# A change to a kernel

A Trainium2 kernel in raw Bass. Each change is traced through the code before it is run; then its result is given, and at the end why.

## The inputs

From the reference program:

~~~python
D_MODEL = 1024
BATCH = 1
SEQ = 512
DEPTH = 1
CHUNK = 64
Q_BLOCK = 128
NORM_EPS = 1e-6
MLA_HEADS = 8
MLA_Q_RANK = 384
MLA_KV_RANK = 256
MLA_NOPE = 64
MLA_ROPE = 32
MLA_QK_DIM = MLA_NOPE + MLA_ROPE
MLA_V = 64
ROPE_THETA = 10000.0
FOX_HEADS = 8
FOX_HEAD_DIM = 64
FOX_WIDTH = FOX_HEADS * FOX_HEAD_DIM
SSM_HEADS = 16
SSM_HEAD_DIM = 64
SSM_INNER = SSM_HEADS * SSM_HEAD_DIM
SSM_GROUPS = 2
SSM_STATE = 128
SSM_CONV = 4
SSM_XBC = SSM_INNER + 2 * SSM_GROUPS * SSM_STATE
D_FF = 2816
FFN_CONV = 3
N_BRANCH = 3
MLA_OUT = MLA_HEADS * MLA_V
MLA_IN = MLA_Q_RANK + MLA_KV_RANK + MLA_ROPE
FOX_IN = 3 * FOX_WIDTH + FOX_HEADS
SSM_IN = SSM_INNER + SSM_XBC + SSM_HEADS
GATE_IN = N_BRANCH * D_MODEL
D_IN = MLA_IN + FOX_IN + SSM_IN + GATE_IN
PLE_DIM = 256
BRANCH_WIDTH = D_MODEL // 2
N_BRANCH_2 = 4
SG_BLOCK = 128
SG_GROUPS = 4
SG_WIDTH = BRANCH_WIDTH
GLA_HEADS = 4
GLA_DK = 64
GLA_DV = BRANCH_WIDTH // GLA_HEADS
GLA_RANK = 16
GLA_TAU = 16.0
ATT_HEADS = 8
ATT_BAND = 9
def setup_inputs(seed=0):
    out = dict(first_inputs(seed))
    for name, value in second_inputs(seed + 1).items():
        if name != "x":
            out[name + "_2"] = value
    return out
def setup_inputs(seed=0):
    import zlib
    import numpy as np
    out = dict(_drawn_inputs(seed))
    spreads = {}
    factors = {'norm_mix_g': 3.041,
     'b_gate': 8.0,
     'mla_q_norm_g': 8.0,
     'mla_kv_norm_g': 8.0,
     'mla_q_gain': 8.0,
     'mla_k_gain': 8.0,
     'fox_q_gain': 8.0,
     'fox_k_gain': 8.0,
     'ssm_conv_b': 22.78,
     'ssm_D': 180.979,
     'ssm_norm_g': 20.242,
     'norm_ffn_g': 3.566,
     'ffn_conv_b': 7.219,
     'sg_ln_g_2': 42.073,
     'sg_ln_b_2': 172.765,
     'gla_b_a_2': 5.881,
     'gla_norm_g_2': 37.459,
     'conv_dw_b_2': 19.132,
     'conv_ln_g_2': 145.233,
     'conv_ln_b_2': 200.0,
     'b_gate_2': 29.6,
     'norm3_g_2': 200.0,
     'b_ple_gate_2': 200.0,
     'norm1_g_2': 2.783,
     'sg_b_2': 29.363,
     'gla_w_a2_2': 3.502,
     'att_rel_bias_2': 24.466,
     'norm2_g_2': 8.0,
     'p_2': 8.0,
     'w_ple_gate_2': 8.0,
     'w_ple_2': 8.0}
    for name, (base, spread) in spreads.items():
        noise = np.random.default_rng([zlib.crc32(name.encode()), seed]).standard_normal(out[name].shape)
        drawn = base * np.exp(spread * noise) if base else spread * noise
        out[name] = __import__('jax').numpy.asarray(drawn.astype(out[name].dtype))
    for name, factor in factors.items():
        out[name] = (out[name] * factor).astype(out[name].dtype)
    return out
~~~

## The kernel

This version passes the check below. Parts that the changes do not touch are left out, as marked.

~~~python
from contextlib import ExitStack
import numpy as np
import concourse.bass as bass
from concourse import mybir
F32 = mybir.dt.float32
F32R = mybir.dt.float32r
I32 = mybir.dt.int32
ALU = mybir.AluOpType
ACT = mybir.ActivationFunctionType
AX = mybir.AxisListType.X
P = 128
EPS = 1e-6
# ... lines 13 to 17 left out
def build(nc, A, out):
    S, DM = A["x"].shape[1:]
    NT = S // P
    KT = DM // P
    ROPE = 32
    NOPE = 64
    DQ = NOPE + ROPE
    HEADS = 8
    HD = 64
    SH = A["ssm_D"].shape[1]
    QR = A["mla_w_uq"].shape[1]
    KVR = A["mla_w_ukv"].shape[1]
    DFF = A["ffn_w_down"].shape[1]
    FT = DFF // P
    FA = FT // 2 + 1
    RING = 3
# ... lines 34 to 39 stand in the diff
            return ctx.enter_context(nc.sbuf_tensor(name, shape, dt))
# ... lines 41 to 46 stand in the diff
        with ExitStack() as again:
            WL = again.enter_context(nc.sbuf_tensor("WL", [P, RING, SLAB], F32R))
        W = sb("W", [P, RING, SLAB])
# ... lines 50 to 54 left out
        ident = sb("ident", [P, P])
        ones = sb("ones", [P, P])
        mask = sb("mask", [P, S])
        tri = sb("tri", [P, P])
        stat = sb("stat", [P, 64])
        stat2 = sb("stat2", [P, 64])
# ... lines 61 to 70 left out
        hb = sb("hb", [P, 8])
# ... lines 72 to 77 left out
        def at(off, *shape, area=None):
            n = int(np.prod(shape))
            v = (arena if area is None else area)[:, off:off + n]
            if len(shape) == 1:
                return v
            names = "abcd"[:len(shape)]
            return v.rearrange(f"p ({' '.join(names)}) -> p {' '.join(names)}",
                               **{c: s for c, s in zip(names, shape)})
        def bc(ap, shape):
            return ap.to_broadcast(shape)
        pe_done = sem("pe_done")
# ... lines 89 to 98 left out
        consts = sem("consts")
        rows_zero = sem("rows_zero")
        first_params_in = sem("first_params_in")
# ... lines 102 to 107 stand in the diff
        dve_chain = sem("dve_chain")
        pool_chain = sem("pool_chain")
        var_ready = sem("var_ready")
# ... lines 111 to 116 stand in the diff
        head_squares = sem("head_squares")
        dve_taps = sem("dve_taps")
        pool_taps = sem("pool_taps")
# ... lines 120 to 123 left out
        heads_ready = sem("heads_ready")
        probs_ready = sem("probs_ready")
        soft_ready = sem("soft_ready")
        f_ready = sem("f_ready")
# ... lines 128 to 213 left out
        GLU, CONV = 23040, 6144
        first_params = [p for p in place if p[1] < P]
        slab_of = {}
        def use(eng, name):
            eng.wait_ge(pe_done, R[name] + 1)
            return ps[R[name] % NB]
        def freed(ins, name):
            ins.then_inc(bank_free[R[name] % NB], 1)
        def taken(eng, name):
            eng.wait_ge(bank_free[R[name] % NB], R[name] // NB + 1)
# ... lines 224 to 228 left out
        def _(pe):
            parts = [0]
            def bank(name):
                r = len(R)
                R[name] = r
                slab_of[name] = len(slabs) - 1
                if r >= NB:
                    pe.wait_ge(bank_free[r % NB], r // NB)
                return ps[r % NB]
            def slab(kt, cols, *pieces):
                i = len(slabs)
                slabs.append((kt, cols, pieces))
                release.append(None)
                pe.wait_ge(slab_lo, i + 1)
                return [w[:, i % RING, 0:kt * cols].rearrange("p (k n) -> p k n", k=kt) for w in (WH, WL)]
            def slab_read():
                release[-1] = (pe_done, len(R))
# ... lines 246 to 252 left out
            def gemm_f(name, w, kt, c0, tiles, src, n0=0):
                for c in range(tiles):
                    b = bank((name, n0 + c))
                    for k in range(kt):
                        sl = slice(c0 + c * P, c0 + (c + 1) * P)
                        mm = product(b[:, :], [x[:, k, sl] for x in w], src(k), k == 0, k == kt - 1)
                    mm.then_inc(pe_done, 1)
            def gemm_t(name, w, kt, c0, n, src, half=0):
                for t in range(NT):
                    b = bank((name, t, half))
                    for k in range(kt):
                        mm = product(b[:, 0:n], src(k, t), [x[:, k, c0:c0 + n] for x in w], k == 0, k == kt - 1)
                    mm.then_inc(pe_done, 1)
            def gemm_t_long(name, full, c0, src, half=0, k0=0, kn=None):
                kn = KT if kn is None else kn
                banks = [bank((name, t, half)) for t in range(NT)]
                starts = list(range(kn % 4 - 4 if kn % 4 else 0, kn, 4))
                for ks in starts:
                    kt = ks + 4 - max(ks, 0)
                    ks = max(ks, 0)
                    w = slab(kt, 512, full[:, k0 + ks:k0 + ks + kt, c0:c0 + 512])
                    last_slab = ks + kt == kn
                    for t in range(NT):
                        for k in range(kt):
                            mm = product(banks[t][:, :], src(ks + k, t), [x[:, k, :] for x in w],
                                         ks + k == 0, last_slab and k == kt - 1)
                        if last_slab:
                            mm.then_inc(pe_done, 1)
                    if not last_slab:
                        mm.then_inc(slab_part, 1)
                        parts[0] += 1
                        release[-1] = (slab_part, parts[0])
                for t in range(NT):
                    slab_of[name, t, half] = len(slabs) - 1
                slab_read()
# ... lines 288 to 292 left out
            def hn(k):
                normed(k)
                return HH[:, k, :], HL[:, k, :]
            def hnt(k, t):
# ... lines 297 to 300 left out
            def win(c0, c1, name="w_in"):
                return A[name][0, :, c0:c1].rearrange("(k p) n -> p k n", p=P)
            def norm(tag, n):
                banks = [bank((tag, k)) for k in range(KT)]
                for t in range(NT):
                    pe.wait_ge(xn_ready, NT * n + t + 1)
                    for k in range(KT):
                        tr = pe.transpose(banks[k][:, t * P:(t + 1) * P],
                                          at(XN, NT, DM)[:, t, k * P:(k + 1) * P], ident[:, :])
# ... lines 310 to 316 stand in the diff
                    if s < N:
                        h, t = divmod(s, NT)
                        b = bank((tag, "S", s))
                        n = (t + 1) * P
                        if s == 0:
# ... lines 322 to 327 stand in the diff
                        b = bank((tag, "PT", i))
                        if i == 0:
                            keep_clock(b, KEEP["weights"])
                        pe.wait_ge(probs_ready, base + i + 1)
                        for kb in range(t + 1):
                            tr = pe.transpose(b[:, kb * P:(kb + 1) * P], p[:, i % 4, kb * P:(kb + 1) * P],
                                              ident[:, :])
                        tr.then_inc(pe_done, 1)
                    i = s - LAG_O
                    if 0 <= i < N:
# ... lines 338 to 340 left out
                        for kb in range(t + 1):
                            mm = pe.matmul(b[:, 0:HD], pts[:, i % 3, kb * P:(kb + 1) * P],
                                           v[:, kb, h * HD:(h + 1) * HD], start=(kb == 0), stop=(kb == t))
                        mm.then_inc(pe_done, 1)
                taken(pe, (tag, "O", N - 1))
                for k in range(4):
                    b = bank((tag, "OT", k))
                    for t in range(NT):
                        tr = pe.transpose(b[:, t * P:(t + 1) * P], o[:, t, k * P:(k + 1) * P], ident[:, :])
                    tr.then_inc(pe_done, 1)
            def turn_heads(tag, which, src, d):
                for h in range(HEADS):
                    b = bank((tag, which, h))
                    for t in range(NT):
                        tr = pe.transpose(b[0:d, t * P:(t + 1) * P], src[:, t, h, 0:d], ident[:, :])
                    tr.then_inc(pe_done, 1)
            def pe_init():
                pe.wait_ge(consts, 1)
                pe.wait_ge(first_params_in, 16 * len(first_params))
                pe.transpose(bank(("par", 0))[:, 0:P], rows[:, 0, :], ident[:, :]).then_inc(pe_done, 1)
            def pe_mla():
# ... lines 362 to 369 left out
                for i in range(1, NPAR):
                    b = bank(("par", i))
                    pe.transpose(b[:, 0:P], rows[:, i, :], ident[:, :]).then_inc(pe_done, 1)
                sq = at(15360, 5, S)
                cg = pair(2048, 5)
                taken(pe, ("c", 5))
                b = bank("kr")
                for t in range(NT):
                    tr = pe.transpose(b[:, t * ROPE:(t + 1) * ROPE], at(1024, S)[0:ROPE, t * P:(t + 1) * P],
                                      ident[0:ROPE, 0:ROPE])
# ... lines 380 to 390 stand in the diff
                    gemm_t("uq", w, 3, 0, 384, lambda k, t: [c[:, k, t * P:(t + 1) * P] for c in cg], half)
                    slab_read()
                w = slab(2, HEADS * P, A["mla_w_ukv"][0].rearrange("(k p) n -> p k n", p=P))
# ... lines 394 to 430 stand in the diff
                    w = slab(KT, 256, win(2216 + 256 * q, 2472 + 256 * q))
                    gemm_t("z", w, KT, 0, 256, hnt, q)
                    slab_read()
                def turn_conv(c):
# ... lines 435 to 437 left out
                    for t in range(NT):
                        tr = pe.transpose(b[:, t * P:(t + 1) * P], src[:, t * P:(t + 1) * P], ident[:, :])
                    tr.then_inc(pe_done, 1)
# ... lines 441 to 455 left out
                SS = at(19456, S)
                b = bank("ss")
                pe.wait_ge(ssm_rows, 3)
                for t in range(NT):
                    tr = pe.transpose(b[:, t * P:(t + 1) * P], SS[:, t * P:(t + 1) * P], ident[:, :])
                tr.then_inc(pe_done, 1)
                b = bank("cdec")
                EB = at(22536, NT, P)
                for t in range(NT):
                    mm = pe.matmul(b[:, t * SH:(t + 1) * SH], EB[0:SH, t, :], ident[0:SH, 0:SH],
                                   start=True, stop=True)
                mm.then_inc(pe_done, 1)
# ... lines 468 to 470 left out
                def yturn(t):
                    for half in range(2):
                        b = bank(("yT", t, half))
                        pe.wait_ge(yn_ready, t + 1)
                        for k in range(4):
                            tr = pe.transpose(b[:, k * P:(k + 1) * P],
                                              at(12288, NT, DM)[:, t, (4 * half + k) * P:(4 * half + k + 1) * P],
                                              ident[:, :])
                        tr.then_inc(pe_done, 1)
                for t in range(NT):
# ... lines 481 to 483 left out
                    for g in range(2):
                        mm = pe.matmul(b[:, g * P:(g + 1) * P], BC[:, g, tok], BC[:, 2 + g, tok],
                                       start=True, stop=True)
                    mm.then_inc(pe_done, 1)
                    def arow(q):
# ... lines 489 to 493 left out
                        mm.then_inc(pe_done, 1)
                    arow(0)
                    arow(1)
                    if t > 0:
                        taken(pe, ("up", t - 1, 1))
                        for g in range(2):
                            b = bank(("yo", t, g))
                            pe.matmul(b[:, :], BC[:, 2 + g, tok], St[:, g * 512:(g + 1) * 512],
                                      start=True, stop=True).then_inc(pe_done, 1)
                    if t < NT - 1:
                        for g in range(2):
# ... lines 505 to 508 left out
                            pe.matmul(b[:, :], Bt[:, t, g * P:(g + 1) * P], xw[:, g * 512:(g + 1) * 512],
                                      start=True, stop=True).then_inc(pe_done, 1)
# ... lines 511 to 779 left out
        def _(pool):
            chain = [0]
            def link(ins):
                chain[0] += 1
                ins.then_inc(pool_chain, 1)
                pool.wait_ge(pool_chain, chain[0])
# ... lines 786 to 805 left out
            def pool_ssm():
# ... lines 807 to 809 left out
                TS = at(19968, NT, P)
# ... lines 811 to 816 left out
                for t in range(NT):
# ... lines 818 to 826 left out
                    pool.tensor_tensor(hv(x), hv(x), bc(drow[:, :].unsqueeze(2), HQ), ALU.mult).then_inc(xd_ready, 1)
# ... lines 828 to 851 left out
            def pool_band():
# ... lines 853 to 855 left out
                pool.dma_start(rel_dram, bc(at(18752, 640)[0:HEADS, :].unsqueeze(1), [HEADS, P, 640])).then_inc(rel_out, 16)
# ... lines 857 to 874 left out
        def _(act):
            chain = [0]
            roots = [0]
            made = [0]
            def split(upto):
                while made[0] < min(upto + 1, len(slabs)):
                    j = made[0]
                    n = slabs[j][0] * slabs[j][1]
                    act.wait_ge(slab_in[j % RING], 16 * loaded(j))
                    act.activation(WH[:, j % RING, 0:n], W[:, j % RING, 0:n], ACT.Copy).then_inc(slab_hi, 1)
                    made[0] += 1
            def result(name):
                split(slab_of[name] + 1)
                return use(act, name)
            def link(ins):
                chain[0] += 1
                ins.then_inc(act_chain, 1)
                act.wait_ge(act_chain, chain[0])
            def root(view):
                roots[0] += 1
                act.wait_ge(var_ready, roots[0])
                act.activation(view, view, ACT.Sqrt).then_inc(root_ready, 1)
            def act_init():
                xr = A["x"][0].rearrange("(t p) d -> p t d", p=P)
                for t in range(NT):
                    act.dma_start(X[:, t, :], xr[:, t, :]).then_inc(x_in[t], 16)
                act.wait_ge(rows_zero, 1)
                for ap, start, n in first_params:
                    act.dma_start(rows[start % P:start % P + n, start // P, 0:ap.shape[1]], ap)\
                        .then_inc(first_params_in, 16)
            def square(t):
                act.activation(at(JUNK, NT, DM)[:, t, :], X[:, t, :], ACT.Square, accum_out=stat[:, t:t + 1])\
# ... lines 907 to 912 stand in the diff
                    if tag is None:
                        act.wait_ge(x_in[t], 16)
                    else:
                        taken(act, (tag, t, 1))
                    square(t)
                if n == 0:
                    split(1)
                    taken(act, ("par", 0))
# ... lines 921 to 927 stand in the diff
                    if s < N:
                        n = (s % NT + 1) * P
# ... lines 930 to 935 stand in the diff
                        b = use(act, (tag, "PT", i))
                        if i >= 3:
                            use(act, (tag, "O", i - 3))
                        freed(act.activation(pts[:, i % 3, 0:n], b[:, 0:n], ACT.Copy), (tag, "PT", i))
                for k in range(4):
                    b = use(act, (tag, "OT", k))
                    freed(act.activation(dst[:, k, :], b[:, :], ACT.Copy), (tag, "OT", k))
            def act_turn(tag, which, dst, d, gcol):
                for h in range(HEADS):
                    b = use(act, (tag, which, h))
                    freed(act.activation(dst[0:d, h, :], b[0:d, :], ACT.Copy, scale=gq[0:d, gcol:gcol + 1]), (tag, which, h))
            def act_mla():
# ... lines 948 to 954 stand in the diff
                freed(act.activation(at(1024, S)[0:ROPE, :], b[0:ROPE, :], ACT.Copy), ("c", 5))
                split(slab_of["kr"] + 2)
                root(stat[:, 0:8])
                act.wait_ge(cos_arg, 1)
                act.activation(hb[0:SH, 5:6], hb[0:SH, 2:3], ACT.Exp)
                act.activation(cosin[:, :, :, :], cosin[:, :, :, :], ACT.Sin).then_inc(cos_done, 1)
                Q, K, V = at(7168, NT, HEADS, DQ), at(10240, NT, HEADS, DQ), at(13312, NT, HEADS, HD)
                split(slab_of["ukv", 0, 0])
                sq = at(15360, 3072).rearrange("p (t h d) -> p t h d", t=NT, h=HEADS)
                for t in range(NT):
                    taken(act, ("uq", t, 1))
                    ins = act.activation(sq[:, t], Q[:, t], ACT.Square)
                ins.then_inc(head_squares, 1)
                root(stat2[:, 0:32])
                act.wait_ge(rst_ready, 1)
                for half in range(2):
                    for t in range(NT):
# ... lines 972 to 974 left out
                        act.activation(K[:, t, hs, 0:NOPE], bv[:, :, 0:NOPE], ACT.Copy, scale=stat[:, 4 + t:5 + t])
                        freed(act.activation(V[:, t, hs, :], bv[:, :, NOPE:P], ACT.Copy, scale=stat[:, 4 + t:5 + t]), ("ukv", t, half))
                taken(act, ("ukv", NT - 1, 1))
# ... lines 978 to 988 stand in the diff
                link(act.activation(a, v, ACT.Abs))
# ... lines 990 to 1016 stand in the diff
                    for t in range(NT):
                        b = result(("z", t, q))
                        freed(act.activation(SZ[:, t, q * 256:(q + 1) * 256], b[:, 0:256], ACT.Silu), ("z", t, q))
                raw, acc, BC = at(20480, 2, 516), at(21512, 2, S), at(16384, 4, S)
                act.wait_ge(pool_zero, 2)
                def silu(c):
                    act.wait_ge(acc_ready, c + 1)
                    dst = acc[:, c % 2, :] if c < 8 else BC[:, c - 8, :]
                    act.activation(dst, acc[:, c % 2, :], ACT.Silu).then_inc(act_ready, 1)
# ... lines 1026 to 1038 left out
                SS = at(19456, S)
# ... lines 1040 to 1057 left out
                def scale(t):
                    act.wait_ge(ssm_rs, t + 1)
                    act.activation(xt[:, t, :], xt[:, t, :], ACT.Copy, scale=stat[:, t:t + 1]).then_inc(yn_ready, 1)
# ... lines 1061 to 1071 left out
            def act_gates(tag, kts, bname, sums):
# ... lines 1073 to 1075 left out
                for n, kt in enumerate(kts):
# ... lines 1077 to 1080 left out
                    for k in range(kt):
                        act.activation(ys[:, k0 + k, :], at(y0 + k * S, S), ACT.Copy).then_inc(hi_ready, 1)
                    y0 += kt * S
                    for cc in range(2):
# ... lines 1085 to 1092 left out
                        if n == len(kts) - 1:
                            for c in range(4):
# ... lines 1095 to 1097 left out
                                act.activation(mg[:, k, :], MG[:, k, :], ACT.Copy).then_inc(hi_ready, 1)
# ... lines 1099 to 1268 left out
        def _(dve):
# ... lines 1270 to 1273 left out
            def split(upto):
                while made[0] < min(upto + 1, len(slabs)):
                    j = made[0]
                    n = slabs[j][0] * slabs[j][1]
                    dve.wait_ge(slab_hi, j + 1)
                    dve.tensor_tensor(WL[:, j % RING, 0:n], W[:, j % RING, 0:n], plain(WH[:, j % RING, 0:n]),
                                      ALU.subtract).then_inc(slab_lo, 1)
                    made[0] += 1
            def result(name):
                split(slab_of[name] + 1)
                return use(dve, name)
            def copied(name):
                split(slab_of[name] + 1)
                taken(dve, name)
# ... lines 1288 to 1295 left out
            def link(ins):
                chain[0] += 1
                ins.then_inc(dve_chain, 1)
                dve.wait_ge(dve_chain, chain[0])
            def rstd(view, n):
                roots[0] += 1
                dve.tensor_scalar(view, view, 1.0 / n, EPS, ALU.mult, ALU.add).then_inc(var_ready, 1)
                dve.wait_ge(root_ready, roots[0])
                link(dve.reciprocal(view, view))
# ... lines 1305 to 1308 left out
            def dve_tables():
# ... lines 1310 to 1345 left out
                dve.tensor_scalar(hb[0:SH, 4:5], hb[0:SH, 5:6], -1.0, None, ALU.mult).then_inc(par_ready, 1)
                dve.wait_ge(par_ready, 1)
            def scaled(t, nth, dst):
                dve.wait_ge(ssq_ready, SSQ[nth] + t + 1)
# ... lines 1350 to 1355 stand in the diff
                        if half == 1:
                            scaled(t, n, at(XN, NT, DM)[:, t, :]).then_inc(xn_ready, 1)
                if tag is None:
                    taken(dve, ("par", 0))
                    for t in range(NT):
                        scaled(t, n, at(XN, NT, DM)[:, t, :]).then_inc(xn_ready, 1)
# ... lines 1362 to 1368 stand in the diff
                    if s < N:
                        t = s % NT
                        n = (t + 1) * P
                        b = use(dve, (tag, "S", s))
                        if s >= 4:
                            use(dve, (tag, "PT", s - 4))
# ... lines 1375 to 1380 stand in the diff
                        b = use(dve, (tag, "O", i))
                        dve.wait_ge(probs_ready, base + i + 1)
                        link(dve.reciprocal(rowinv[:, i:i + 1], rowsum[:, i:i + 1]))
                        freed(dve.tensor_scalar(o[:, t, h * HD:(h + 1) * HD], b[:, 0:HD], rowinv[:, i:i + 1],
                                               None, ALU.mult), (tag, "O", i))
            def head_norm(T, sq, d, col0, nth):
                Tv = T.rearrange("p t h d -> p (t h) d")[:, :, 0:d]
                sv = sq.rearrange("p (a d) -> p a d", d=d)
                st = stat2[:, col0:col0 + 32]
                dve.wait_ge(head_squares, nth)
                link(dve.tensor_reduce(st, sv, AX, ALU.add))
                rstd(st, d)
                link(dve.tensor_tensor(Tv, Tv, bc(st.unsqueeze(2), [P, 32, d]), ALU.mult))
            def rope(T, gain, tmp):
                H2 = ROPE // 2
                Tv = T.rearrange("p t h d -> p (t h) d")
# ... lines 1397 to 1408 left out
            def dve_mla():
                Q, K = at(7168, NT, HEADS, DQ), at(10240, NT, HEADS, DQ)
                ch, cl = split_at(2048, 5, S), split_at(2048 + 5 * S, 5, S)
                for i in range(5):
# ... lines 1413 to 1418 stand in the diff
                                        [P, NT, HEADS, ROPE])), "kr")
                split(slab_of["kr"] + 2)
                b = use(dve, "cstat")
# ... lines 1422 to 1425 left out
                dve.nop().then_inc(rst_ready, 1)
                dve_tables()
                Qf = at(7168, NT, HEADS * DQ)
                for half in range(2):
                    for t in range(NT):
                        b = result(("uq", t, half))
# ... lines 1432 to 1473 stand in the diff
                def take(c):
                    b = use(dve, ("xtok", c))
                    src = b[:, :].rearrange("p (t f) -> p t f", t=NT)
                    dst = xt[:, :, c * P:(c + 1) * P] if c < 8 else Bt[:, :, (c - 8) * P:(c - 7) * P]
                    freed(dve.tensor_copy(dst, src), ("xtok", c))
                for c in range(12):
# ... lines 1480 to 1486 left out
                    for j in range(1, 4):
                        ins = dve.scalar_tensor_tensor(y, r[:, j:j + S], pcol("ssm_w", 12 * j + c), y,
# ... lines 1489 to 1491 left out
                    ins.then_inc(acc_ready, 1)
                    if 2 <= c < 12:
                        take(c - 2)
                SS = at(19456, S)
                v, a = at(23552, S)[0:SH, :], at(24064, S)[0:SH, :]
                w = at(24576, S)[0:SH, :]
                EB = at(22536, NT, P)
                split(slab_of["z", 0, 2])
                dve.wait_ge(soft_ready, 2)
# ... lines 1501 to 1504 left out
                for t in range(NT):
                    tok = slice(t * P, (t + 1) * P)
                    ins = dve.tensor_tensor_scan(SS[0:SH, tok], bc(ones[0:SH, 0:1], [SH, P]), a[:, tok], 0.0,
                                                 ALU.mult, ALU.add)
                ins.then_inc(ssm_rows, 1)
# ... lines 1510 to 1515 left out
                last = dve.tensor_copy(EB[0:SH, :, :],
                                       bc(SS[96:96 + SH, :].rearrange("p (t l) -> p t l", t=NT)[:, :, P - 1:P],
                                          [SH, NT, P]))
                last.then_inc(ssm_rows, 1)
                split(slab_of["z", 0, 3] + 1)
                TS, CD = at(19968, NT, P), stat2[:, 0:NT * SH]
# ... lines 1522 to 1536 left out
                def variance(t):
# ... lines 1538 to 1540 left out
                    dve.tensor_scalar(v, v, 1.0 / DM, EPS, ALU.mult, ALU.add).then_inc(var_ready, 1)
                def reciprocal(t):
                    dve.wait_ge(root_ready, roots[0])
                    dve.reciprocal(stat[:, t:t + 1], stat[:, t:t + 1]).then_inc(ssm_rs, 1)
# ... lines 1545 to 1920 left out
    shape = inputs["x"].shape
# ... lines 1922 to 1925 left out
~~~

## The check

Each version is built for the chip and then run in the instruction-level simulator with its race detector on. The run must end, and the outputs must be finite and agree with the reference within bounds. A version can fail by a data race, a semaphore race, a deadlock, NaN or inf, wrong values, a read of memory that it has not written, or a refusal by the build. The simulator fills memory that was never written with NaN and refuses most reads of bytes that still belong to an earlier tile.

## Change 1, to the kernel above

~~~diff
--- before.py
+++ after.py
@@ -34,6 +34,8 @@
     SLAB = 256 * KT
     NB = 8
     LAG_T, LAG_O = 3, 5
+    FK_AT, FT_AT, FV_AT = 4, 10, 18
+    FQ_NORM, FK_NORM = 7, 13
     stages = STAGES if STOP is None else STAGES[:STAGES.index(STOP) + 1]
     with ExitStack() as ctx:
         def sb(name, shape, dt=F32):
@@ -41,6 +43,15 @@
         def sem(name):
             return ctx.enter_context(nc.semaphore(name))
         X = sb("X", [P, NT, DM])
+        spare = X[:, :, :].rearrange("p t d -> p (t d)")
+        def beside(off, *shape):
+            n = int(np.prod(shape))
+            v = spare[:, off:off + n]
+            if len(shape) == 1:
+                return v
+            names = "abcd"[:len(shape)]
+            return v.rearrange(f"p ({' '.join(names)}) -> p {' '.join(names)}",
+                               **{c: s for c, s in zip(names, shape)})
         HH, HL = sb("HH", [P, KT, S], F32R), sb("HL", [P, KT, S], F32R)
         AREA = 25600
         WH = sb("WH", [P, RING, SLAB], F32R)
@@ -102,6 +113,7 @@
         params_in = sem("params_in")
         small_in = sem("small_in")
         x_in = [sem(f"x_in{t}") for t in range(NT)]
+        x_again = sem("x_again")
         ple_added = sem("ple_added")
         out_done = sem("out_done")
         act_chain = sem("act_chain")
@@ -111,6 +123,9 @@
         root_ready = sem("root_ready")
         par_ready = sem("par_ready")
         ssq_ready = sem("ssq_ready")
+        square_sums = sem("square_sums")
+        head_sums = sem("head_sums")
+        squares_in = sem("squares_in")
         xn_ready = sem("xn_ready")
         mask_ready = sem("mask_ready")
         glu_ready = sem("glu_ready")
@@ -310,7 +325,7 @@
                         if t == NT - 1:
                             tr.then_inc(pe_done, 1)
                 waited[:] = [tag, 0]
-            def attention(tag, nth, before, lhs, rhs, v, p, pts, o):
+            def attention(tag, nth, before, lhs, rhs, v, p, pts, o, beside_scores=None):
                 N = HEADS * NT
                 base = N * nth
                 for s in range(N + LAG_O):
@@ -322,6 +337,8 @@
                             keep_clock(b, KEEP["scores"])
                             taken(pe, before)
                         pe.matmul(b[:, 0:n], lhs(h, t), rhs(h, n), start=True, stop=True).then_inc(pe_done, 1)
+                        if beside_scores is not None:
+                            beside_scores(s)
                     i = s - LAG_T
                     if 0 <= i < N:
                         t = i % NT
@@ -380,11 +397,11 @@
                 tr.then_inc(pe_done, 1)
                 b = bank("cstat")
                 taken(pe, ("c", 4))
-                for j, (k0, kn) in enumerate(((0, 3), (3, 2))):
+                pe.wait_ge(square_sums, 2)
+                for j, k in enumerate((0, 3)):
                     for t in range(NT):
-                        for k in range(kn):
-                            mm = pe.matmul(b[:, 4 * j + t:4 * j + t + 1], sq[:, k0 + k, t * P:(t + 1) * P],
-                                           ones[:, 0:1], start=(k == 0), stop=(k == kn - 1))
+                        mm = pe.matmul(b[:, 4 * j + t:4 * j + t + 1], sq[:, k, t * P:(t + 1) * P],
+                                       ones[:, 0:1], start=True, stop=True)
                 mm.then_inc(pe_done, 1)
                 for half in range(2):
                     w = slab(3, 384, A["mla_w_uq"][0].rearrange("(k p) n -> p k n", p=P)[:, :, half * 384:half * 384 + 384])
@@ -394,37 +411,41 @@
                 for half in range(2):
                     gemm_t("ukv", w, 2, half * 512, 512, lambda k, t: [c[:, 3 + k, t * P:(t + 1) * P] for c in cg], half)
                 slab_read()
+                full = A["w_in"][0].rearrange("(k p) n -> p k n", p=P)
+                gemm_t_long("fq", full, 672, hnt)
+                w = slab(KT, P, win(2208, 2208 + P))
+                gemm_f("fsm", w, KT, 0, 1, hn)
+                slab_read()
                 pe.wait_ge(heads_ready, 1)
                 turn_heads("mla", "QT", at(7168, NT, HEADS, DQ), DQ)
                 pe.wait_ge(heads_ready, 2)
                 turn_heads("mla", "KT", at(10240, NT, HEADS, DQ), DQ)
                 QT, KT_ = at(15360, HEADS, S), at(19456, HEADS, S)
+                def beside_scores(s):
+                    if s == FK_AT:
+                        gemm_t_long("fk", full, 1184, hnt)
+                    elif s == FT_AT:
+                        pe.wait_ge(f_ready, 1)
+                        b = bank("FT")
+                        Fc = at(6144, S)
+                        for t in range(NT):
+                            tr = pe.transpose(b[:, t * HEADS:(t + 1) * HEADS], Fc[0:HEADS, t * P:(t + 1) * P],
+                                              ident[0:HEADS, 0:HEADS])
+                        tr.then_inc(pe_done, 1)
+                    elif s == FV_AT:
+                        gemm_t_long("fv", full, 1696, hnt)
                 attention("mla", 0, ("mla", "KT", HEADS - 1), lambda h, t: QT[0:DQ, h, t * P:(t + 1) * P],
                           lambda h, n: KT_[0:DQ, h, 0:n],
-                          at(13312, NT, 512), at(2048, 4, S), at(4096, 3, S), at(23552, NT, 512))
+                          at(13312, NT, 512), at(2048, 4, S), at(4096, 3, S), at(23552, NT, 512), beside_scores)
             def pe_fox():
-                full = A["w_in"][0].rearrange("(k p) n -> p k n", p=P)
-                gemm_t_long("fq", full, 672, hnt)
-                gemm_t_long("fk", full, 1184, hnt)
-                w = slab(KT, P, win(2208, 2208 + P))
-                gemm_f("fsm", w, KT, 0, 1, hn)
-                slab_read()
-                gemm_t_long("fv", full, 1696, hnt)
-                pe.wait_ge(f_ready, 1)
-                b = bank("FT")
-                Fc = at(24704, S)
-                for t in range(NT):
-                    tr = pe.transpose(b[:, t * HEADS:(t + 1) * HEADS], Fc[0:HEADS, t * P:(t + 1) * P],
-                                      ident[0:HEADS, 0:HEADS])
-                tr.then_inc(pe_done, 1)
                 pe.wait_ge(heads_ready, 3)
-                turn_heads("fox", "QT", at(4096, NT, HEADS, 66), 66)
+                turn_heads("fox", "QT", beside(0, NT, HEADS, 66), 66)
                 pe.wait_ge(heads_ready, 4)
-                turn_heads("fox", "KT", at(6208, NT, HEADS, 66), 66)
-                QT, KT_ = at(10368, HEADS, S), at(14464, HEADS, S)
+                turn_heads("fox", "KT", at(7168, NT, HEADS, 66), 66)
+                QT, KT_ = at(15360, HEADS, S), at(19456, HEADS, S)
                 attention("fox", 1, ("fox", "KT", HEADS - 1), lambda h, t: QT[0:66, h, t * P:(t + 1) * P],
                           lambda h, n: KT_[0:66, h, 0:n],
-                          at(8320, NT, 512), at(20608, 4, S), at(22656, 3, S), at(18560, NT, 512))
+                          at(9280, NT, 512), at(4096, 4, S), at(11328, 3, S), at(23552, NT, 512))
             def pe_ssm():
                 acc = at(21512, 2, S)
                 def z(q):
@@ -907,6 +928,9 @@
                     .then_inc(ssq_ready, 1)
                 root(stat[:, t:t + 1])
             def act_norm(n, gain, tag=None):
+                if n == 1:
+                    xr = A["x"][0].rearrange("(t p) d -> p t d", p=P)
+                    act.dma_start(X[:, :, :], xr).then_inc(x_again, 16)
                 if tag is not None:
                     act_only_splits(tag)
                 for t in range(NT):
@@ -921,7 +945,7 @@
                 for k in range(KT):
                     b = use(act, (f"n{n + 1}", k))
                     act.activation(HH[:, k, :], b[:, :], ACT.Copy, scale=pcol(gain, k)).then_inc(hi_ready, 1)
-            def attention(tag, nth, p, pts, dst):
+            def attention(tag, nth, p, pts, dst, beside_scores=None):
                 N = HEADS * NT
                 base = N * nth
                 for s in range(N + LAG_T):
@@ -930,6 +954,8 @@
                         taken(act, (tag, "S", s))
                         act.activation(p[:, s % 4, 0:n], p[:, s % 4, 0:n], ACT.Exp, bias=rowneg[:, s:s + 1],
                                        scale=-1.0, accum_out=rowsum[:, s:s + 1]).then_inc(probs_ready, 1)
+                        if beside_scores is not None:
+                            beside_scores(s)
                     i = s - LAG_T
                     if 0 <= i < N:
                         n = (i % NT + 1) * P
@@ -948,7 +974,7 @@
                 cg, sq = split_at(2048, 5, S), at(15360, 5, S)
                 for i in range(5):
                     b = result(("c", i))
-                    act.activation(sq[:, i, :], b[:, :], ACT.Square)
+                    act.activation(sq[:, i, :], b[:, :], ACT.Square).then_inc(squares_in, 1)
                     act.activation(cg[:, i, :], b[:, :], ACT.Copy,
                                    scale=pcol("q_g", i) if i < 3 else pcol("kv_g", i - 3)).then_inc(hi_ready, 1)
                 b = result(("c", 5))
@@ -978,11 +1004,46 @@
                 taken(act, "kr")
                 act.activation(at(19456, 3072).rearrange("p (a d) -> p a d", d=DQ),
                                K.rearrange("p t h d -> p (t h) d"), ACT.Square).then_inc(head_squares, 1)
+                split(slab_of["fsm", 0])
                 root(stat2[:, 32:64])
+                Qa, Ka, V2 = beside(0, NT, HEADS, 66), at(7168, NT, HEADS, 66), at(9280, NT, 512)
+                for t in range(NT):
+                    b = result(("fq", t, 0))
+                    freed(act.activation(Qa[:, t, :, 0:HD], b[:, :].rearrange("p (h d) -> p h d", h=HEADS), ACT.Copy), ("fq", t, 0))
                 act.wait_ge(par_ready, 1)
+                b = result(("fsm", 0))
+                v, a = at(5632, S)[0:HEADS, :], at(6144, S)[0:HEADS, :]
+                softplus(v, a, b[0:HEADS, :], hb[0:HEADS, 3:4], -1.0, ("fsm", 0))
+                split(slab_of["fk", 0, 0])
                 act_turn("mla", "QT", at(15360, HEADS, S), DQ, 0)
                 act_turn("mla", "KT", at(19456, HEADS, S), DQ, 1)
-                attention("mla", 0, at(2048, 4, S), at(4096, 3, S), at(0, 4, S))
+                def fox_squares(T):
+                    act.activation(beside(2112, 3 * HEADS, HD), T.rearrange("p t h d -> p (t h) d")[:, 0:3 * HEADS, 0:HD], ACT.Square)
+                    act.activation(at(6656, HEADS, HD), T.rearrange("p t h d -> p (t h) d")[:, 3 * HEADS:, 0:HD], ACT.Square)\
+                        .then_inc(head_squares, 1)
+                def beside_scores(s):
+                    if s == FK_AT:
+                        split(slab_of["fk", 0, 0])
+                        for t in range(NT):
+                            b = result(("fk", t, 0))
+                            freed(act.activation(Ka[:, t, :, 0:HD], b[:, :].rearrange("p (h d) -> p h d", h=HEADS), ACT.Copy), ("fk", t, 0))
+                    elif s == FQ_NORM:
+                        taken(act, ("fq", NT - 1, 0))
+                        fox_squares(Qa)
+                    elif s == FQ_NORM + 2:
+                        root(stat2[:, 0:32])
+                    elif s == FK_NORM:
+                        taken(act, ("fk", NT - 1, 0))
+                        act.wait_ge(head_sums, 3)
+                        fox_squares(Ka)
+                    elif s == FK_NORM + 2:
+                        root(stat2[:, 32:64])
+                    elif s == FV_AT:
+                        split(slab_of["fv", 0, 0])
+                        for t in range(NT):
+                            b = result(("fv", t, 0))
+                            freed(act.activation(V2[:, t, :], b[:, :], ACT.Copy), ("fv", t, 0))
+                attention("mla", 0, at(2048, 4, S), at(4096, 3, S), at(0, 4, S), beside_scores)
             def softplus(v, a, ps_in, bias, scale, name):
                 freed(act.activation(v, ps_in, ACT.Identity, bias=bias, scale=scale), name)
                 taken(act, name)
@@ -990,27 +1051,9 @@
                 link(act.activation(a, a, ACT.Exp, scale=-1.0))
                 act.activation(a, a, ACT.Ln, bias=1.0).then_inc(soft_ready, 1)
             def act_fox():
-                Ka, V = at(6208, NT, HEADS, 66), at(8320, NT, 512)
-                for t in range(NT):
-                    b = result(("fk", t, 0))
-                    freed(act.activation(Ka[:, t, :, 0:HD], b[:, :].rearrange("p (h d) -> p h d", h=HEADS), ACT.Copy), ("fk", t, 0))
-                Qa = at(4096, NT, HEADS, 66)
-                for T, off, last in ((Qa, 10368, "fq"), (Ka, 14464, "fk")):
-                    taken(act, (last, NT - 1, 0))
-                    act.activation(at(off, 2048).rearrange("p (a d) -> p a d", d=HD),
-                                   T.rearrange("p t h d -> p (t h) d")[:, :, 0:HD], ACT.Square)\
-                        .then_inc(head_squares, 1)
-                b = result(("fsm", 0))
-                v, a = at(23168, S)[0:HEADS, :], at(23680, S)[0:HEADS, :]
-                softplus(v, a, b[0:HEADS, :], hb[0:HEADS, 3:4], -1.0, ("fsm", 0))
-                for t in range(NT):
-                    b = result(("fv", t, 0))
-                    freed(act.activation(V[:, t, :], b[:, :], ACT.Copy), ("fv", t, 0))
-                root(stat2[:, 0:32])
-                root(stat2[:, 32:64])
-                act_turn("fox", "QT", at(10368, HEADS, S), 66, 2)
-                act_turn("fox", "KT", at(14464, HEADS, S), 66, 3)
-                attention("fox", 1, at(20608, 4, S), at(22656, 3, S), at(2048, 4, S))
+                act_turn("fox", "QT", at(15360, HEADS, S), 66, 2)
+                act_turn("fox", "KT", at(19456, HEADS, S), 66, 3)
+                attention("fox", 1, at(4096, 4, S), at(11328, 3, S), at(2048, 4, S))
             def act_ssm():
                 SZ = at(8192, NT, DM)
                 def z(q):
@@ -1350,6 +1393,8 @@
                 rstd(stat[:, t:t + 1], DM)
                 return dve.tensor_scalar(dst, X[:, t, :], stat[:, t:t + 1], None, ALU.mult)
             def dve_norm(n, gain, tag=None):
+                if n == 1:
+                    dve.wait_ge(x_again, 16)
                 for half in range(2 if tag is not None else 0):
                     for t in range(NT):
                         add(tag, t, half)
@@ -1362,7 +1407,7 @@
                     split(1)
                 for k in range(KT):
                     low_of_product(HL[:, k, :], (f"n{n + 1}", k), pcol(gain, k), HH[:, k, :])
-            def attention(tag, nth, p, mask, o):
+            def attention(tag, nth, p, mask, o, beside_scores=None):
                 N = HEADS * NT
                 base = N * nth
                 for s in range(N + LAG_O + 1):
@@ -1375,6 +1420,8 @@
                         freed(dve.tensor_tensor_reduce(out=p[:, s % 4, 0:n], in0=b[:, 0:n], in1=mask(s // NT)[:, S - n:S],
                                                  scale=1.0, scalar=3.0e38, op0=ALU.add, op1=ALU.min,
                                                  accum_out=rowneg[:, s:s + 1]), (tag, "S", s))
+                        if beside_scores is not None:
+                            beside_scores(s)
                     i = s - LAG_O - 1
                     if 0 <= i < N:
                         h, t = divmod(i, NT)
@@ -1413,6 +1460,12 @@
                     low_of_product(cl[:, i, :], ("c", i), pcol("q_g", i) if i < 3 else pcol("kv_g", i - 3),
                                    ch[:, i, :])
                 split(slab_of["kr"] + 1)
+                sq = at(15360, 5, S)
+                dve.wait_ge(squares_in, 3)
+                link(dve.tensor_tensor(sq[:, 0, :], sq[:, 0, :], sq[:, 1, :], ALU.add))
+                dve.tensor_tensor(sq[:, 0, :], sq[:, 0, :], sq[:, 2, :], ALU.add).then_inc(square_sums, 1)
+                dve.wait_ge(squares_in, 5)
+                dve.tensor_tensor(sq[:, 3, :], sq[:, 3, :], sq[:, 4, :], ALU.add).then_inc(square_sums, 1)
                 b = use(dve, "kr")
                 freed(dve.tensor_copy(K[:, :, :, NOPE:DQ],
                                      bc(b[:, 0:NT * ROPE].rearrange("p (t d) -> p t d", t=NT).unsqueeze(2),
@@ -1432,42 +1485,56 @@
                         freed(dve.tensor_scalar(Qf[:, t, half * 384:half * 384 + 384], b[:, 0:384],
                                                 stat[:, t:t + 1], None, ALU.mult), ("uq", t, half))
                 taken(dve, ("uq", NT - 1, 1))
+                split(slab_of["ukv", 0, 0] + 1)
                 head_norm(Q, at(15360, 3072), DQ, 0, 1)
+                copied(("ukv", NT - 1, 1))
+                split(slab_of["fq", 0, 0])
                 rope(Q, qgr, at(15360, 2048))
                 dve.nop().then_inc(heads_ready, 1)
-                copied(("ukv", NT - 1, 1))
                 taken(dve, "kr")
+                split(slab_of["fsm", 0])
                 head_norm(K, at(19456, 3072), DQ, 32, 2)
                 rope(K, kgr, at(19456, 2048))
                 dve.nop().then_inc(heads_ready, 1)
+                split(slab_of["fk", 0, 0])
+                Qa, Ka = beside(0, NT, HEADS, 66), at(7168, NT, HEADS, 66)
+                def beside_scores(s):
+                    if s == 2:
+                        dve.wait_ge(soft_ready, 1)
+                        v, a = at(5632, S)[0:HEADS, :], at(6144, S)[0:HEADS, :]
+                        link(dve.scalar_tensor_tensor(v, v, 0.0, a, ALU.max, ALU.add))
+                        dve.tensor_tensor_scan(a, bc(ones[0:HEADS, 0:1], [HEADS, S]), v, 0.0, ALU.mult, ALU.subtract)\
+                            .then_inc(f_ready, 1)
+                    elif s == FK_AT:
+                        split(slab_of["fk", 0, 0] + 1)
+                    elif s == FT_AT:
+                        b = use(dve, "FT")
+                        f = b[:, 0:NT * HEADS].rearrange("p (t h) -> p t h", t=NT)
+                        dve.tensor_copy(Qa[:, :, :, HD], f)
+                        freed(dve.tensor_scalar(Ka[:, :, :, HD + 1], f, -1.0, None, ALU.mult), "FT")
+                        dve.memset(Qa[:, :, :, HD + 1], 1.0)
+                        dve.memset(Ka[:, :, :, HD], 1.0)
+                    elif s == FQ_NORM:
+                        fox_norm(Qa, 0, 3)
+                    elif s == FK_NORM:
+                        fox_norm(Ka, 32, 4)
+                    elif s == FV_AT:
+                        split(slab_of["fv", 0, 0] + 1)
                 dve.wait_ge(mask_ready, 1)
-                attention("mla", 0, at(2048, 4, S), lambda h: mask, at(23552, NT, 512))
+                attention("mla", 0, at(2048, 4, S), lambda h: mask, at(23552, NT, 512), beside_scores)
+            def fox_norm(T, col0, nth):
+                Tv = T.rearrange("p t h d -> p (t h) d")[:, :, 0:HD]
+                st = stat2[:, col0:col0 + 32]
+                dve.wait_ge(head_squares, nth)
+                dve.tensor_reduce(st[:, 0:3 * HEADS], beside(2112, 3 * HEADS, HD), AX, ALU.add)
+                ins = dve.tensor_reduce(st[:, 3 * HEADS:], at(6656, HEADS, HD), AX, ALU.add)
+                ins.then_inc(head_sums, 1)
+                link(dve.nop())
+                rstd(st, HD)
+                dve.tensor_tensor(Tv, Tv, bc(st.unsqueeze(2), [P, 32, HD]), ALU.mult).then_inc(heads_ready, 1)
             def dve_fox():
-                Qa, Ka = at(4096, NT, HEADS, 66), at(6208, NT, HEADS, 66)
-                for t in range(NT):
-                    b = result(("fq", t, 0))
-                    freed(dve.tensor_copy(Qa[:, t, :, 0:HD], b[:, :].rearrange("p (h d) -> p h d", h=HEADS)), ("fq", t, 0))
-                split(slab_of["fv", NT - 1, 0] + 1)
-                dve.wait_ge(soft_ready, 1)
-                v, a, sp, Fc = (at(23168 + 512 * i, S)[0:HEADS, :] for i in range(4))
-                link(dve.scalar_tensor_tensor(sp, v, 0.0, a, ALU.max, ALU.add))
-                dve.tensor_tensor_scan(Fc, bc(ones[0:HEADS, 0:1], [HEADS, S]), sp, 0.0, ALU.mult, ALU.subtract)\
-                    .then_inc(f_ready, 1)
-                b = use(dve, "FT")
-                f = b[:, 0:NT * HEADS].rearrange("p (t h) -> p t h", t=NT)
-                dve.tensor_copy(Qa[:, :, :, HD], f)
-                freed(dve.tensor_scalar(Ka[:, :, :, HD + 1], f, -1.0, None, ALU.mult), "FT")
-                link(dve.memset(Qa[:, :, :, HD + 1], 1.0))
-                taken(dve, "FT")
-                taken(dve, ("fq", NT - 1, 0))
-                head_norm(Qa, at(10368, 2048), HD, 0, 3)
-                dve.nop().then_inc(heads_ready, 1)
-                link(dve.memset(Ka[:, :, :, HD], 1.0))
-                taken(dve, ("fk", NT - 1, 0))
-                head_norm(Ka, at(14464, 2048), HD, 32, 4)
-                dve.nop().then_inc(heads_ready, 1)
                 dve.wait_ge(mask_ready, 2)
-                attention("fox", 1, at(20608, 4, S), lambda h: mask, at(18560, NT, 512))
+                attention("fox", 1, at(4096, 4, S), lambda h: mask, at(23552, NT, 512))
             def dve_ssm():
                 raw, acc = at(20480, 2, 516), at(21512, 2, S)
                 xt, Bt = at(12288, NT, DM), at(18432, NT, 256)
~~~

### Trace

1. The hunks, in order.
- Constants: FK_AT 4, FT_AT 10, FV_AT 18, FQ_NORM 7, FK_NORM 13.
- `spare`/`beside`: a flat view of X, 4·1024 = 4096 columns.
- New semaphores: `x_again`, `square_sums`, `head_sums`, `squares_in`.
- PE `attention`: a `beside_scores(s)` hook after each score matmul.
- PE `cstat`: waits `square_sums` 2 and reads only sq[0] and sq[3].
- PE: `fq` and `fsm` move after `ukv`; `fk`, `FT` and `fv` move into the mla attention; fox operands move to `beside(0)`, 7168, 9280, 15360, 19456, 4096, 11328, 23552.
- ACT: X is reloaded at n == 1; `squares_in` is incremented; fq copies, softplus, fk, fv, squares and roots move into `act_mla`.
- DVE: adds the squares; waits `x_again`; new `split` calls around both `head_norm` calls; fox work moves into the hook; `fox_norm` is new.

2. X as scratch. Does it fit, and is it restored? Qa takes 4·8·66 = 2112 columns, and the squares at 2112 take 24·64 = 1536, ending at 3648 of 4096. The first-norm reads of X end before `xn_ready`, PE transposes those rows, and ACT writes Qa only after an `fq` result. Before the reload, ACT has passed every `use(act, ("fox", "QT", h))` and the KT ones, which follow `heads_ready` 3 and 4, so the DVE reductions and the PE reads are behind it. `dve.wait_ge(x_again, 16)` stands before `add`. This closes.

3. The sum of squares. ACT increments `squares_in` five times in order. DVE waits for 3, links sq[0]+sq[1], then adds sq[2] and increments `square_sums` to 1; it waits for 5, adds sq[4] to sq[3], and reaches 2. PE waits for 2 before its reads. Does DVE block ahead of this? `split(slab_of["kr"] + 1)` needs ACT's high half of the first uq slab, which ACT makes without `cstat`, either in its c results or in `split(slab_of["kr"] + 2)`. The needed slot comes from the c products, already released. The step closes, and both inputs of each add lie in SBUF on all 128 partitions.

4. Slab numbers. Let u be the first slab after `kr`, so `slab_of["kr"]` = u−1. The printed PE code then creates uq half 0 = u, uq half 1 = u+1, ukv = u+2, fq = u+3 and u+4 (starts 0 and 4, kt = 4, 4·512 = 2048 columns), fsm = u+5, fk = u+6 and u+7, fv = u+8 and u+9. `bank` sets `slab_of[name] = len(slabs) - 1`, so every ukv bank maps to u+2.

5. Who makes the halves? ACT's `split(upto)` makes slabs 0..upto and increments `slab_hi` once each; DVE's `split` waits `dve.wait_ge(slab_hi, j + 1)` for slab j. DVE's wait is thus met only if ACT has already reached slab j in its own order.

6. ACT in `act_mla`, by hand:
- c results, then `split(slab_of["kr"] + 2)`: up to u+1.
- `root(stat[:, 0:8])`.
- `split(slab_of["ukv", 0, 0])`: up to u+2, so `slab_hi` = u+3. It needs slab u−1 released, a c slab, so it proceeds.
- four `taken(act, ("uq", t, 1))`, the squares, and `head_squares` to 1.
- `root(stat2[:, 0:32])`: waits on `var_ready` for the next root.
- only afterwards the ukv loop, whose first lines are left out; whatever they split comes after this root.

7. DVE at the same stretch:
- `result(("uq", t, 0))` splits to u+1 and `result(("uq", t, 1))` to u+2; ACT supplies both, so all uq banks are freed and ACT's `taken` passes.
- `taken(dve, ("uq", NT - 1, 1))` passes.
- the added `split(slab_of["ukv", 0, 0] + 1)` asks for slab u+3: `wait_ge(slab_hi, u + 4)`.
- only then `head_norm(Q, at(15360, 3072), DQ, 0, 1)`, whose `rstd` increments `var_ready`.

8. Could `slab_hi` reach u+4 by another road? The printed increment is in ACT's `split`, and no call of it lies between `split(slab_of["ukv", 0, 0])` and the root. All lines of ACT between those two are printed and the diff does not alter them. `min(upto + 1, len(slabs))` does not shorten DVE's request, since the list continues well past u+3.

9. Could `var_ready` be ahead, letting ACT pass the root? `rstd` increments once and ACT's `root` waits for its own running number; the visible pairing is one for one. Before this root DVE has supplied the norm roots and the one for `stat[:, 0:8]`, after which `rst_ready` is signalled. Some lines around `cstat` and in `dve_tables` are not shown, but a surplus there would let ACT take a square root before `head_norm` had written that view, which a kernel that passes does not do. The old order was safe because slab u+3 was first asked for by `copied(("ukv", NT - 1, 1))`, after `head_norm` and `rope`.

10. So ACT waits for `var_ready` from `head_norm(Q)`, and DVE waits, ahead of that `head_norm`, for `slab_hi` = u+4, which ACT gives only after the root. The Trainium skill states that the ScalarE and VectorE queues are strict FIFO and that engines meet only through semaphores, so neither passes its wait. PE finishes ukv on what it has, at the latest stops at `slab_lo` for fq, and cannot break the cycle.

11. The rest, briefly. The K norm's `split(slab_of["fsm", 0])` is matched by ACT's `split(slab_of["fsm", 0])` before `root(stat2[:, 32:64])`; that pair is ordered well, in contrast to the Q one. In the attention, `FQ_NORM + 2` takes the root after `fox_squares` at s = 7, and `head_sums` 3 is met at DVE's first `fox_norm`, as `tensor_reduce` on both parts precedes the increment. `FT` waits `f_ready`, made at DVE's s = 2, before PE's s = 10. No earlier fault shows.

12. Weighing. Everything before the first head norm closes. The cycle between `root(stat2[:, 0:32])` and the added split holds on every schedule, since it rests on program order alone and not on timing. The forecast is a hang in the MLA part, long before any result is compared.

Verdict before the run: it deadlocks (chance of passing: 4 in 100).

### Result

The version deadlocked.

~~~text
DeadlockException: Deadlock detected!
simulate(): machine quiescent with 11 timeline(s) still parked — deadlock:
  Core 0: DVE waits for ACT, ACT waits for DVE.
  Core 0: DVE is stuck at I-14145 (TensorTensor, kernel.py:1322): slab_hi (Sem112) is 6 and must be >= 7. ACT I-11842 (Activation, kernel.py:905) would add 1, but comes 2 instructions after I-11839, where ACT is stuck; 161 more instructions would add to it.
  Core 0: ACT is stuck at I-11839 (Activation, kernel.py:917): var_ready (Sem135) is 5 and must be >= 6. DVE I-14149 (TensorScalarPtr, kernel.py:1345) would add 1, but comes 2 instructions after I-14145, where DVE is stuck; 32 more instructions would add to it.
  Core 0: PE is stuck at I-423 (EventSemaphore, just before kernel.py:265): bank_free5 (Sem106) is 3 and must be >= 4. ACT I-11845 (Activation, kernel.py:1002) would add 1, but comes 4 instructions after I-11839, where ACT is stuck; 99 more instructions would add to it.
  Core 0: SP is stuck at I-11080 (DMACopy, kernel.py:787): slab_part (Sem115) is 0 a
~~~

## Trying a fix

Steps 7 and 10: ACT's `var_ready` 5 against 6 is their root, DVE's `slab_hi` 6 against 7 their split, with u = 3. An ACT split before the root keeps DVE's early split. `FQ_NORM + 2`, `FK_NORM + 2` and `head_sums` 3 also deadlock; `link(dve.nop())` is doubtful.

~~~diff
--- before.py
+++ after.py
@@ -992,4 +992,5 @@
                     ins = act.activation(sq[:, t], Q[:, t], ACT.Square)
                 ins.then_inc(head_squares, 1)
+                split(slab_of["ukv", 0, 0] + 1)
                 root(stat2[:, 0:32])
                 act.wait_ge(rst_ready, 1)
@@ -1031,11 +1032,9 @@
                         taken(act, ("fq", NT - 1, 0))
                         fox_squares(Qa)
-                    elif s == FQ_NORM + 2:
                         root(stat2[:, 0:32])
                     elif s == FK_NORM:
                         taken(act, ("fk", NT - 1, 0))
-                        act.wait_ge(head_sums, 3)
+                        act.wait_ge(head_sums, 1)
                         fox_squares(Ka)
-                    elif s == FK_NORM + 2:
                         root(stat2[:, 32:64])
                     elif s == FV_AT:
@@ -1530,5 +1529,5 @@
                 ins = dve.tensor_reduce(st[:, 3 * HEADS:], at(6656, HEADS, HD), AX, ALU.add)
                 ins.then_inc(head_sums, 1)
-                link(dve.nop())
+                dve.wait_ge(head_sums, nth - 2)
                 rstd(st, HD)
                 dve.tensor_tensor(Tv, Tv, bc(st.unsqueeze(2), [P, 32, HD]), ALU.mult).then_inc(heads_ready, 1)
~~~

Slab u+3 needs only slab u released, so ACT can make it before the root. `fox_norm` at s = 7 and 13 now meets its root in the same hook, before ACT needs the next score. It raises `head_sums` to 1, then 2, so ACT waits for 1 and DVE for `nth - 2`, after its reductions. The remaining risk is an arena overlap with left-out Pool work, or a race that the hang hid. Chance of passing: 72 in 100.

The patched version passed the check.

The run confirms that the three hunks together pass; none was tested alone, and the version was not run on a chip. The patch cures four waits, namely DVE's for slab u+3, DVE's two for a root in `fox_norm` and ACT's for `head_sums` 3, and keeps DVE's early split. It gives up the two score steps between squares and root: at s = 7 and 13 ACT now waits in the root for DVE's sums before its next exponential. No run shows whether the check would refuse `link(dve.nop())`. The PSUM page of the Trainium skill states that the increment of a nop run by the sequencer does not signal that earlier engine instructions have completed. If this nop is of that kind, the link did not order the reductions before `rstd`; the patch waits on the increment of the second reduction instead.

## Why change 1 failed

The deciding rule, in-order issue with semaphore waits, rests on the Trainium skill: ScalarE and VectorE queues are strict FIFO. By it a chip would hang too (not run). Before the change the lines were protected by order alone: DVE asked for the first slab after `ukv` only in `copied(("ukv", NT - 1, 1))`, when ACT's root had already been served.

The trace in hindsight. Steps 6, 7 and 10 decided it, and step 9's five earlier roots match the count that ACT had reached.

Step 11 is false in one clause: "`head_sums` 3 is met at DVE's first `fox_norm`". Each call adds one, so the first gives 1, and the second waits for `head_squares` 4, which ACT posts only after that wait: a deadlock. Step 11 also passed over the root cycle: in `fox_norm` at s = 7 DVE waits for a root that ACT takes at s = 9, after scores that DVE has yet to free, and s = 13 against s = 15 has the same form. The first hang kept all of these from being reached; the patched version has none of them.

The result settles step 9's doubt about unshown lines: no surplus `var_ready` existed. It also fits step 10: PE likely waits at the first fq bank, before `slab_lo`.

To carry over. When a wait is moved ahead of work that another in-order engine is waiting for, write both engines' orders side by side and count the semaphore at each wait. For each new wait value, add up every increment that can precede it.
